# A change to a kernel

A Trainium2 kernel in Tile. Each change is traced through the code before it is run; then its result is given, and at the end why.

## The inputs

From the reference program:

~~~python
D_MODEL = 1024
BATCH = 1
SEQ = 256
DEPTH = 2
PLE_DIM = 256
D_FF = 2816
D_RNN = D_MODEL
RNN_BLOCKS = 16
RNN_BW = D_RNN // RNN_BLOCKS
CONV_W = 4
RG_C = 8.0
N_HEADS = 8
HEAD_DIM = 128
D_ATTN = N_HEADS * HEAD_DIM
Q_BLOCK = 128
N_IN = 2 * D_RNN + 3 * D_ATTN + N_HEADS + 2 * D_MODEL
EPS = 1e-6
GRID_W = 64
CTX_LEN = 256
CONV_WIDTH = 31
CONV_PAD = (CONV_WIDTH - 1) // 2
N_Q_HEADS = 16
N_KV_HEADS = 4
HEAD_DIM_2 = 64
WINDOW = 128
BLOCK = 128
ROPE_BASE = 10000.0
NORM_EPS = 1e-6
N_MOD = 9
N_CONV_LAYERS = (DEPTH + 1) // 2
N_ATTN_LAYERS = DEPTH // 2
Q_DIM = N_Q_HEADS * HEAD_DIM_2
KV_DIM = N_KV_HEADS * HEAD_DIM_2
_drawn_inputs = setup_inputs
def setup_inputs(seed=0):
    out = dict(first_inputs(seed))
    for name, value in second_inputs(seed + 1).items():
        if name != "x":
            out[name + "_2"] = value
    return out
def setup_inputs(seed=0):
    import zlib
    import numpy as np
    out = dict(_drawn_inputs(seed))
    spreads = {}
    factors = {'merge_b': 8.0,
     'rg_ba': 24.613,
     'rg_bx': 8.0,
     'q_norm': 5.802,
     'k_norm': 6.455,
     'ple_norm': 4.62,
     'ple_b_gate': 8.0,
     'conv_pw1_b_2': 8.0,
     'conv_dw_b_2': 5.441,
     'conv_ln_g_2': 2.688,
     'conv_ln_b_2': 7.131,
     'conv_pw2_b_2': 4.57,
     'attn_sink_2': 8.0}
    for name, (base, spread) in spreads.items():
        noise = np.random.default_rng([zlib.crc32(name.encode()), seed]).standard_normal(out[name].shape)
        drawn = base * np.exp(spread * noise) if base else spread * noise
        out[name] = __import__('jax').numpy.asarray(drawn.astype(out[name].dtype))
    for name, factor in factors.items():
        out[name] = (out[name] * factor).astype(out[name].dtype)
    return out
~~~

## The kernel

This version passes the check below. Parts that the changes do not touch are left out, as marked.

~~~python
import math
from contextlib import ExitStack, nullcontext
import numpy as np
import concourse.bass as bass
from concourse import mybir
from concourse._compat import with_exitstack
F32 = mybir.dt.float32
F32R = mybir.dt.float32r
BF16 = mybir.dt.bfloat16
AF = mybir.ActivationFunctionType
ALU = mybir.AluOpType
AX = mybir.AxisListType
PSUM = bass.MemoryType.PSUM
P = 128
D = 1024
KT = 8
S = 256
FF = 2816
FT = 22
EPS = 1e-6
NEG = -1.0e30
RG_C = 8.0
CONVW = 31
CPAD = 15
NPE = 12
BG_IN = 2.2
BG_OUT = 2.6
BG_PLE = 3.0
BG_X = 18.0
WARM = 14
BG_0 = 8.0
RPS = 2
AHEAD = 8
LATE = (7, 8)
NT256 = 6
NT512 = 4
WB = 5
NBIG = 14
ULEN = S + 2 * CPAD
_VSPEC = []
# ... lines 41 to 51 left out
VOFF = {}
NV = 0
# ... lines 54 to 56 left out
NVS = VOFF["ada_b0"][0]
_CSPEC = [("ident", 128), ("tri", 128), ("triT", 128), ("oneh", 8), ("rot", 128), ("cos", 256), ("sin", 256)]
COFF = {}
NC_ = 0
# ... lines 61 to 65 left out
    def put(n, a):
        o, w = COFF[n]
        c[: a.shape[0], o : o + w] = a
# ... lines 69 to 90 left out
def _lay_ffin(w):
    return w.reshape(KT, P, 2, FT, P).transpose(3, 1, 2, 0, 4).reshape(FT, P, 2 * KT * P)
def _lay_ffout(w):
    return w.reshape(FT, P, KT, P).transpose(2, 1, 0, 3).reshape(KT, P, FT * P)
def _lay_cols(w, width):
    n = w.shape[1] // width
    return w.reshape(KT, P, n, width).transpose(2, 1, 0, 3).reshape(n, P, KT * width)
def _lay_ws(w):
    n = w.shape[1] // (2 * P)
    return w.reshape(KT, P, n, 2, P).transpose(2, 1, 3, 0, 4).reshape(n, P, 2 * KT * P)
def _col(v):
    return v.reshape(-1, P).T
def layout(inputs):
# ... lines 104 to 109 left out
    def put(n, x):
        o, w = VOFF[n]
        vec[: x.shape[0], o : o + w] = x
# ... lines 113 to 132 left out
    out["vec"] = vec
    out["cs"] = np.broadcast_to(np.stack([a["c_2"][0], a["c_ctx_2"]]), (P, 2, D))
    out["cst"] = _constants()
    for l in range(2):
# ... lines 137 to 160 left out
        out[f"pT{l}"] = a["p"][l, 0].T.reshape(2, P, S).transpose(1, 0, 2).reshape(P, 2 * S)
        out[f"ada{l}"] = a["ada_w_2"][l].T.reshape(36, 2, P, D).transpose(0, 2, 1, 3)
    w = a["conv_pw1_w_2"][0]
    out["pw1"] = w.reshape(KT, P, 2, KT, P).transpose(3, 1, 2, 0, 4).reshape(KT, P, 2048)
# ... lines 165 to 175 left out
def tile_body(ctx, tc, I, out, stop=None, dbg=None):
    nc = tc.nc
    V, A, G, T = nc.vector, nc.scalar, nc.gpsimd, nc.tensor
    cp = ctx.enter_context(tc.tile_pool(name="cp", bufs=1))
    wp = ctx.enter_context(tc.tile_pool(name="wp", bufs=WB))
    big = ctx.enter_context(tc.tile_pool(name="big", bufs=NBIG))
    tp = ctx.enter_context(tc.tile_pool(name="tp", bufs=2))
    sp = ctx.enter_context(tc.tile_pool(name="sp", bufs=8))
    pm = ctx.enter_context(tc.tile_pool(name="pm", bufs=4, space=PSUM))
    pst = ctx.enter_context(tc.tile_pool(name="pst", bufs=3, space=PSUM))
    pad = ctx.enter_context(tc.tile_pool(name="pad", bufs=1, space=PSUM))
    uid = [0]
    def nm(s):
        uid[0] += 1
        return f"{s}_{uid[0]}"
    X = cp.tile([P, KT, 2 * S], F32, tag="X", name="X")
    vec = cp.tile([P, NVS], F32, tag="vec", name="vec")
    ones = cp.tile([P, P], F32, tag="ones", name="ones")
    V.memset(ones, 1.0)
    nc.sync.dma_start(vec[:, 0:8], I["vec"][:, 0:8])
    raw0 = wp.tile([P, 2048], F32, tag="wraw", name="wraw0", bufs=2)
# ... lines 197 to 200 left out
    def vc(n, j=0, w=1):
        return vec[:, VOFF[n][0] + j : VOFF[n][0] + j + w]
    mhalf = cp.tile([P, 8], F32, tag="mhalf", name="mhalf")
    V.memset(mhalf, -0.5)
    ident = cp.tile([P, P], F32, tag="ident", name="ident")
    identb = cp.tile([P, P], BF16, tag="identb", name="identb")
    tri = cp.tile([P, P], BF16, tag="trib", name="trib")
    triT = cp.tile([P, P], BF16, tag="triTb", name="triTb")
    oneh = cp.tile([40, 8], F32R, tag="onehr", name="onehr")
    def constants():
        nc.sync.dma_start(vec[:, 8:], I["vec"][:, 8:NVS])
        t = bigt([P, NC_])
        nc.sync.dma_start(t, I["cst"])
        c = lambda n: t[:, COFF[n][0] : COFF[n][0] + COFF[n][1]]
        V.tensor_copy(ident, c("ident"))
        V.tensor_copy(identb, c("ident"))
        V.tensor_copy(tri, c("tri"))
        V.tensor_copy(triT, c("triT"))
        V.tensor_copy(oneh, c("oneh")[:40])
    newest = [None, None]
    class Chunk:
        def __init__(self, src, E=2048, raw=None):
            if raw is None:
                raw = wp.tile([P, 2048], F32, tag="wraw", name=nm("wraw"), bufs=2)
                newest[0] = nc.sync.dma_start(raw[:, :E], src).ins
            self.p = []
            for o in range(0, E, 1024):
                e = min(1024, E - o)
                hi = wp.tile([P, 1024], F32R, tag="whi", name=nm("whi"))
                lo = wp.tile([P, 1024], F32R, tag="wlo", name=nm("wlo"))
                A.copy(hi[:, :e], raw[:, o : o + e])
                V.tensor_sub(lo[:, :e], raw[:, o : o + e], hi[:, :e])
                self.p.append((hi, lo))
        def __call__(self, t, w=P):
            hi, lo = self.p[t * w // 1024]
            o = t * w % 1024
            return hi[:, o : o + w], lo[:, o : o + w]
    load = Chunk
    def mm3(o, wh, wl, xh, xl, start, stop):
        T.matmul(o, wh, xh, start=start, stop=False)
        T.matmul(o, wh, xl, start=False, stop=False)
        newest[1] = T.matmul(o, wl, xh, start=False, stop=stop).ins
        return newest[1]
    def after(ins):
        return tc.issue_after(ins) if ins is not None else nullcontext()
    def ps(tag="mm"):
        pool = {"mm": pm, "st": pst, "ad": pad}[tag]
        return pool.tile([P, 512], F32, tag=tag, name=nm("ps" + tag))
    def tmp(w=S, tag=None, dt=F32, bufs=None):
        if tag is None:
            return tp.tile([P, w], dt, tag=f"t{w}", name=nm("tmp"), bufs=NT256 if w == S else NT512)
        return tp.tile([P, w], dt, tag=tag, name=nm("tmp"), bufs=bufs)
    def sm(w=2):
        return sp.tile([P, 8], F32, tag="sm", name=nm("sm"))[:, :w]
    def bigt(shape, dt=F32):
        n = 1
        for s_ in shape[1:]:
            n *= s_
        t = big.tile([P, 2048], dt, tag="big", name=nm("big"))[:, :n]
        if len(shape) == 3:
            t = t.rearrange("p (a b) -> p a b", a=shape[1])
        elif len(shape) == 4:
            t = t.rearrange("p (a b c) -> p a b c", a=shape[1], b=shape[2])
        return t
    class Sq:
        def __init__(self):
            self.n, self.last = 0, []
        def add(self, src):
            if self.n == 0:
                self.acc = tmp(S, "acc", bufs=4)
                G.tensor_tensor(out=self.acc, in0=src, in1=src, op=ALU.mult)
            elif self.n >= KT - 2:
                self.last.append(tmp())
                A.activation(self.last[-1], src, AF.Square)
            else:
                q = tmp()
                G.tensor_tensor(out=q, in0=src, in1=src, op=ALU.mult)
                G.tensor_tensor(out=self.acc, in0=self.acc, in1=q, op=ALU.add)
            self.n += 1
    def rs_cols(sq, inv, eps):
        p_ = ps("st")
        for i, q in enumerate([sq.acc] + sq.last):
            for m in range(2):
                T.matmul(p_[:, m : m + 1], q[:, m * P : (m + 1) * P], ones[:, 0:1], start=i == 0 and m == 0, stop=i == 2 and m == 1)
        return rs_psum(p_, inv, eps)
    def rs_psum(p_, inv, eps):
        v = sm()
        V.tensor_scalar(v, p_[:, 0:2], inv, eps, ALU.mult, ALU.add)
        r = sm()
        G.tensor_tensor(out=r, in0=v, in1=mhalf[:, 0:2], op=ALU.pow)
        return r
    def bcast(r):
        p_ = ps("st")
        for m in range(2):
            T.matmul(p_[:, m * P : (m + 1) * P], r[:, m : m + 1].to_broadcast([P, P]), ident, start=True, stop=True)
        R = tmp(S, "R")
        A.copy(R, p_[:, 0:S])
        return p_[:, 0:S], R
    def stt(o, a, s, b, op0, op1):
        V.scalar_tensor_tensor(o, a, s, b, op0, op1)
    def split(hi, lo, src):
        A.copy(hi, src)
        V.tensor_sub(lo, src, hi)
    class Pre:
        def __init__(self, gain):
            self.gain = gain
            self.h = None
        def add(self, n):
            if self.h is None:
                self.h = bigt([P, KT, S], F32R)
                self.l = bigt([P, KT, S], F32R)
                self.sq = Sq()
            x = X[:, n, 0:S]
            g = vc(self.gain, n)
            A.activation(self.h[:, n, :], x, AF.Copy, scale=g)
            stt(self.l[:, n, :], x, g, self.h[:, n, :], ALU.mult, ALU.subtract)
            self.sq.add(x)
        def done(self):
            self.r = rs_cols(self.sq, 1.0 / D, EPS)
            self.R = bcast(self.r)[1]
            self.Rb = self.R[:, None, :].to_broadcast([P, 2, S])
    def v2(ap):
        return ap.rearrange("p (a b) -> p a b", a=2)
    def gemm_pair(W, hh, hl):
        b = ps()
        ks = [(j, k) for j in range(2) for k in range(KT - 1)] + [(j, KT - 1) for j in range(2)]
        for j, k in ks:
            mm3(b[:, j * S : (j + 1) * S], *W(j * KT + k), hh[:, k, :], hl[:, k, :], j == 0 and k == 0, j == 1 and k == KT - 1)
        return b
    def ffn1st(pre, fi, fo, after, hook, first=None):
# ... lines 331 to 333 left out
        for f in range(FT):
            b = gemm_pair(first if first and f == 0 else load(I[fi][f]), pre.h, pre.l)
            t = tmp(512)
            V.tensor_tensor(out=v2(t), in0=v2(b), in1=pre.Rb, op=ALU.mult)
# ... lines 338 to 341 left out
            split(ah[f // 8][:, f % 8, :], al[f // 8][:, f % 8, :], a)
            hook("in", f)
        for n in range(KT):
            b = ps()
            for r in range(2):
                W = load(I[fo][n, :, r * 11 * P : (r + 1) * 11 * P], 11 * P)
# ... lines 348 to 352 left out
            after.add(n)
            hook("out", n)
    def softplus_table():
        c2 = cp.tile([P, 16], F32, tag="c2", name="c2")
# ... lines 357 to 374 left out
        m2 = cp.tile([P, 16], F32, tag="m2", name="m2")
        V.tensor_scalar(m2, c2, -2.0, None, ALU.mult)
        return c2, m2
    def atanh2(o, w, z, h):
        V.tensor_tensor(out=z, in0=w, in1=w, op=ALU.mult)
        V.tensor_scalar(h, z, 2.0 / 15, None, ALU.mult)
        for c in (13, 11, 9, 7, 5, 3):
            stt(h, h, 2.0 / c, z, ALU.add, ALU.mult)
        stt(o, h, 2.0, w, ALU.add, ALU.mult)
    def mix(l, pre, after):
# ... lines 385 to 389 left out
        em = sp.tile([P, 2], F32, tag="em", name=nm("em"), bufs=1)
        V.tensor_scalar(em, iv, EPS, None, ALU.mult)
        rk = sp.tile([P, 2], F32, tag="rk", name=nm("rk"), bufs=1)
# ... lines 393 to 414 left out
        dc = tp.tile([40, S], F32R, tag="dc", name=nm("dc"), bufs=1)
# ... lines 416 to 425 left out
        hb_a = sp.tile([P, 8], F32, tag="hba", name=nm("hba"), bufs=1)
        hb_x = sp.tile([P, 8], F32, tag="hbx", name=nm("hbx"), bufs=1)
        hmb = sp.tile([P, 16], F32, tag="hmb", name=nm("hmb"), bufs=1)
# ... lines 429 to 451 left out
        def lru_back(n):
            u, t_ = xb[:, n, :], th[:, n, :]
            stt(u, u, -1.0, t_, ALU.mult, ALU.mult)
            V.tensor_tensor_scan(t_, at[:, n, :], u, 0.0, ALU.mult, ALU.add)
# ... lines 456 to 462 left out
        def gemm_tok(W):
            b = ps()
            for m in range(2):
                for k in range(KT):
                    hx, lx = hh[:, k, m * P : (m + 1) * P], hl[:, k, m * P : (m + 1) * P]
                    mm3(b[:, m * S : (m + 1) * S], hx, lx, *W(k, S), k == 0, k == KT - 1)
            return b
# ... lines 470 to 490 left out
        qg = sp.tile([P, 1], F32, tag="qg", name=nm("qg"), bufs=1)
# ... lines 492 to 521 left out
            sm_ = sm()
            A.activation(p_[:, 0:P], s[:, 0:P], AF.Exp, bias=mx[:, 0:1], accum_out=sm_[:, 0:1])
            A.activation(p_[:, P : 3 * P], s[:, P : 3 * P], AF.Exp, bias=mx[:, 1:2], accum_out=sm_[:, 1:2])
            rc = sm()
            V.reciprocal(rc, sm_)
            V.tensor_scalar(p_[:, 0:P], p_[:, 0:P], rc[:, 0:1], None, ALU.mult)
            V.tensor_scalar(p_[:, P : 3 * P], p_[:, P : 3 * P], rc[:, 1:2], None, ALU.mult)
            pt = ps("st")
            for j in range(3):
                T.transpose(pt[:, j * P : (j + 1) * P], p_[:, j * P : (j + 1) * P], ident)
            pT = tmp(512)[:, 0 : 3 * P]
            A.copy(pT, pt[:, 0 : 3 * P])
            o = ps("ad")
            v0, v1 = vt[:, 0, h * P : (h + 1) * P], vt[:, 1, h * P : (h + 1) * P]
            T.matmul(o[:, 0:P], v0, pT[:, 0:P], start=True, stop=True)
            T.matmul(o[:, P:S], v0, pT[:, P:S], start=True, stop=False)
            T.matmul(o[:, P:S], v1, pT[:, S : 3 * P], start=False, stop=True)
            A.copy(oh[:, h, :], o[:, 0:S])
            V.tensor_tensor(out=ol[:, h, :], in0=o[:, 0:S], in1=oh[:, h, :], op=ALU.subtract)
        def rgate(c):
            b = gemm_pair(load(I[f"rgate{l}"][c]), hh, hl)
            t = tmp(512)
            V.tensor_tensor(out=v2(t), in0=v2(b), in1=Rb, op=ALU.mult)
            A.activation(t, t, AF.Gelu_apprx_tanh)
            g = ya[:, 2 * c : 2 * c + 2, :].rearrange("p a b -> p (a b)")
            V.tensor_tensor(out=g, in0=g, in1=t, op=ALU.mult)
            split(yh[:, 2 * c : 2 * c + 2, :].rearrange("p a b -> p (a b)"), yl[:, 2 * c : 2 * c + 2, :].rearrange("p a b -> p (a b)"), g)
        tg = [bigt([P, KT, S]), bigt([P, KT, S])]
        def mgate(i, c):
            b = gemm_pair(load(I[("ga", "gb")[i] + str(l)][c]), hh, hl)
            t = tmp(512)
            V.tensor_tensor(out=v2(t), in0=v2(b), in1=Rb, op=ALU.mult)
            for j in range(2):
                n = 2 * c + j
                A.activation(tg[i][:, n, :], t[:, j * S : (j + 1) * S], AF.Tanh, bias=hmb[:, i * 8 + n : i * 8 + n + 1], scale=0.5)
        for c in range(4):
            head(2 * c)
            mgate(0, c)
            lru_back(2 * c)
            head(2 * c + 1)
            mgate(1, c)
            lru_back(2 * c + 1)
        for c in range(4):
            rgate(c)
        for c in range(4):
            b = gemm_pair(load(I[f"watt{l}"][c]), oh, ol)
            g = tg[1][:, 2 * c : 2 * c + 2, :].rearrange("p a b -> p (a b)")
            stt(g, g, 1.0, b, ALU.add, ALU.mult)
        mh = bigt([P, KT, S], F32R)
        ml = bigt([P, KT, S], F32R)
        for c in range(4):
            b = gemm_pair(load(I[f"wrnn{l}"][c]), yh, yl)
            g0 = tg[0][:, 2 * c : 2 * c + 2, :].rearrange("p a b -> p (a b)")
            g1 = tg[1][:, 2 * c : 2 * c + 2, :].rearrange("p a b -> p (a b)")
            stt(g0, g0, 1.0, b, ALU.add, ALU.mult)
            V.tensor_tensor(out=g0, in0=g0, in1=g1, op=ALU.add)
            split(mh[:, 2 * c : 2 * c + 2, :].rearrange("p a b -> p (a b)"), ml[:, 2 * c : 2 * c + 2, :].rearrange("p a b -> p (a b)"), g0)
        for c in range(4):
            b = gemm_pair(load(I[f"wo{l}"][c]), mh, ml)
            for j in range(2):
                x = X[:, 2 * c + j, 0:S]
                stt(x, b[:, j * S : (j + 1) * S], 0.5, x, ALU.mult, ALU.add)
                after.add(2 * c + j)
    def ple(l, pre, after, hook):
        pre.done()
        praw = tmp(512)
        nc.sync.dma_start(praw, I[f"pT{l}"])
        phl = bigt([P, 4, S], F32R)
        ph, pl = phl[:, 0:2, :], phl[:, 2:4, :]
        split(ph.rearrange("p a b -> p (a b)"), pl.rearrange("p a b -> p (a b)"), praw)
        hb = sp.tile([P, 8], F32, tag="hba", name=nm("hba"), bufs=1)
        V.tensor_scalar(hb, vc(f"ple_b{l}", 0, 8), 0.5, None, ALU.mult)
        W = load(I[f"pp{l}"])
        pj = bigt([P, KT, S])
        for c in range(4):
            q = ps()
            for j in range(2):
                for k in range(2):
                    mm3(q[:, j * S : (j + 1) * S], *W((2 * c + j) * 2 + k), ph[:, k, :], pl[:, k, :], k == 0, k == 1)
            A.copy(pj[:, 2 * c : 2 * c + 2, :].rearrange("p a b -> p (a b)"), q)
        for c in range(4):
            b = gemm_pair(load(I[f"pg{l}"][c]), pre.h, pre.l)
            t = tmp(512)
            V.tensor_tensor(out=v2(t), in0=v2(b), in1=pre.Rb, op=ALU.mult)
            for j in range(2):
                n = 2 * c + j
                tj = t[:, j * S : (j + 1) * S]
                A.activation(tj, tj, AF.Tanh, bias=hb[:, n : n + 1], scale=0.5)
                stt(tj, tj, 1.0, pj[:, n, :], ALU.add, ALU.mult)
                x = X[:, n, 0:S]
                stt(x, tj, 0.5, x, ALU.mult, ALU.add)
                after.add(n)
            hook("ple", c)
    mods = cp.tile([P, 2, 72, 2], F32, tag="mods", name="mods")
    class Modulation:
        def __init__(self):
            self.todo = [(l, g) for l in range(2) for g in range(36)]
            self.cs = self.here = self.made = None
        def begin(self):
            self.cs = bigt([P, 2, D])
            with after(newest[0]):
                nc.sync.dma_start(self.cs, I["cs"])
            A.activation(self.cs, self.cs, AF.Silu)
        def step(self, l, more=True):
            if self.made:
                raw, o = self.made
                for i in range(2):
                    A.activation(raw[:, i], raw[:, i], AF.Copy, accum_out=o[:, i, 0:1])
                self.made = None
            if self.here:
                raw, o = self.made = self.here
                for i in range(2):
                    junk = tp.tile([P, D], BF16, tag="junk", name=nm("junk"), bufs=1)
                    V.scalar_tensor_tensor(junk, raw[:, i], 1.0, self.cs[:, 1], ALU.mult, ALU.mult, accum_out=o[:, i, 1:2])
                    G.tensor_tensor(out=raw[:, i], in0=raw[:, i], in1=self.cs[:, 0], op=ALU.mult)
                self.here = None
            if more and self.todo and self.todo[0][0] == l:
                g = self.todo.pop(0)[1]
                raw = bigt([P, 2, D])
                with after(newest[0]):
                    nc.sync.dma_start(raw, I[f"ada{l}"][g])
                self.here = raw, mods[:, l, 2 * g : 2 * g + 2, :]
        def end(self, l):
            while self.here or self.made:
                self.step(l, False)
            if not self.todo or self.todo[0][0] != l:
                bias = tmp()[:, 0:72]
                o = VOFF[f"ada_b{l}"][0]
                nc.sync.dma_start(bias, I["vec"][:, o : o + 72])
                V.tensor_tensor(out=mods[:, l], in0=mods[:, l], in1=bias[:, :, None].to_broadcast([P, 72, 2]), op=ALU.add)
    ada = Modulation()
    class Closing:
        def __init__(self):
            self.sq, self.gq = Sq(), Sq()
        def add(self, n):
            x = X[:, n, 0:S]
            self.sq.add(x)
            g = vc("final_norm", n)
            if n == 0:
                self.ga = tmp(S, "acc", bufs=4)
                A.activation(self.ga, x, AF.Square, scale=g)
            else:
                q = tmp()
                A.activation(q, x, AF.Square, scale=g)
                V.tensor_tensor(out=self.ga, in0=self.ga, in1=q, op=ALU.add)
        def cols(self):
            r1 = rs_cols(self.sq, 1.0 / D, EPS)
            p_ = ps("st")
            for m in range(2):
                T.matmul(p_[:, m : m + 1], self.ga[:, m * P : (m + 1) * P], ones[:, 0:1], start=True, stop=True)
            v, r12 = sm(), sm()
            V.tensor_tensor(out=v, in0=r1, in1=r1, op=ALU.mult)
            stt(v, p_[:, 0:2], 1.0 / D, v, ALU.mult, ALU.mult)
            V.tensor_scalar(v, v, EPS, None, ALU.add)
            G.tensor_tensor(out=r12, in0=v, in1=mhalf[:, 0:2], op=ALU.pow)
            V.tensor_tensor(out=r12, in0=r12, in1=r1, op=ALU.mult)
            return r1, r12
    def col(s):
        return slice(s * S, (s + 1) * S)
    def prepare(l):
        for i in range(3):
            sc = mods[:, l, 24 * i + 8 : 24 * i + 16, :]
            stt(sc, sc, 1.0, vc(f"norm_g{l}", 8 * i, 8)[:, :, None].to_broadcast([P, 8, 2]), ALU.add, ALU.mult)
            if i != 1:
                gt = mods[:, l, 24 * i + 16 : 24 * i + 24, :]
                V.tensor_scalar(gt, gt, 0.5, None, ALU.mult)
    def mod(l, i, what, n, s):
        j = 24 * i + 8 * what + n
        return mods[:, l, j, s : s + 1]
    class Act:
        def __init__(self, nt=KT, streams=(0, 1)):
            w = S * len(streams)
            self.o, self.per = streams[0] * S, 2048 // w
            self.hs, self.ls = [[bigt([P, self.per, w], F32R) for _ in range(-(-nt // self.per))] for _ in range(2)]
        def h(self, n, c):
            return self.hs[n // self.per][:, n % self.per, c.start - self.o : c.stop - self.o]
        def l(self, n, c):
            return self.ls[n // self.per][:, n % self.per, c.start - self.o : c.stop - self.o]
    def modnorm(l, i, s, r, H, gain=None):
        Rs = bcast(r)
        for n in range(KT):
            t = tmp()
            g = mod(l, i, 1, n, s) if gain is None else gain[:, n : n + 1]
            stt(t, X[:, n, col(s)], g, Rs[n >= RPS], ALU.mult, ALU.mult)
            A.activation(H.h(n, col(s)), t, AF.Identity, bias=mod(l, i, 0, n, s))
            stt(H.l(n, col(s)), t, mod(l, i, 0, n, s), H.h(n, col(s)), ALU.add, ALU.subtract)
    class After:
        def __init__(self):
            self.sq = [Sq(), Sq()]
        def add(self, n, s):
            self.sq[s].add(X[:, n, col(s)])
        def r(self, s):
            return rs_cols(self.sq[s], 1.0 / D, EPS)
    BOTH = slice(0, 2 * S)
    def pair_s(Ws, H, s, tag="mm"):
        bs = [ps(tag) for _ in Ws]
        js = [(i, j) for i in range(len(Ws)) for j in range(2)]
        order = [(k, q) for k in range(KT) for q in js] if len(Ws) > 1 else [(k, q) for q in js for k in range(KT)]
        for k, (i, j) in order:
            mm3(bs[i][:, j * S : (j + 1) * S], *Ws[i](j * KT + k), H.h(k, col(s)), H.l(k, col(s)), k == 0 and j == 0, k == KT - 1 and j == 1)
        return bs
    def pair_j(W, H):
        bs = [ps(), ps()]
        for j, b in enumerate(bs):
            for k in range(KT):
                mm3(b, *W(j * KT + k), H.h(k, BOTH), H.l(k, BOTH), k == 0, k == KT - 1)
        return bs
    def no_hook(*_):
        pass
    class Feed:
        def __init__(self, l, i, fi, fo):
            self.l, self.i, self.fi, self.fo = l, i, I[fi], I[fo]
        def ins(self, a, f0, f1, H, streams, hook=no_hook, f=None):
            both = len(streams) == 2
            f = f0 if f is None else f
            def use(f, c, g, u):
                t = tmp(512)[:, : c.stop - c.start] if both else tmp()
                A.activation(t, g, AF.Silu)
                V.tensor_tensor(out=t, in0=t, in1=u, op=ALU.mult)
                split(a.h(f - f0, c), a.l(f - f0, c), t)
            while f < f1:
                m = 2 if f == 0 and f1 > 1 else 1
                if m == 2 or not both:
                    Ws = [load(self.fi[f + q]) for q in range(m)]
                    for s in streams[::-1]:
                        for q, b in enumerate(pair_s(Ws, H, s)):
                            use(f + q, col(s), b[:, 0:S], b[:, S:512])
                else:
                    use(f, BOTH, *pair_j(load(self.fi[f]), H))
                f += m
                hook("in", f)
        def outs(self, a, f0, f1, streams, after=None, hook=no_hook, tail=None):
            both = len(streams) == 2
            nf = f1 - f0
            cuts = [(0, nf)] if nf <= 16 else [(0, 11), (11, nf)]
            n = 0
            while n < KT:
                m = 2 if n == 6 and after and both else 1
                Ws = [[load(self.fo[n + e, :, (f0 + p) * P : (f0 + q) * P], (q - p) * P) for p, q in cuts] for e in range(m)]
                for c in [BOTH] if both and m == 1 else [col(s) for s in streams[::-1]]:
                    for e in range(m):
                        b = ps()
                        for j in range(nf):
                            W, o = (Ws[e][0], 0) if j < cuts[0][1] else (Ws[e][1], cuts[1][0])
                            mm3(b[:, 0 : c.stop - c.start], *W(j - o), a.h(j, c), a.l(j, c), j == 0, j == nf - 1)
                        for s in streams[::-1]:
                            if c.start <= s * S < c.stop:
                                x = X[:, n + e, col(s)]
                                stt(x, b[:, s * S - c.start : s * S - c.start + S], mod(self.l, self.i, 2, n + e, s), x, ALU.mult, ALU.add)
                                if after:
                                    after.add(n + e, s)
                    if m == 2 and tail and c.start:
                        tail()
                n += m
                hook("out", n)
        def run(self, H, after, streams, hook=no_hook, tail=None):
            cut = (0, 11, FT) if len(streams) == 2 else (0, FT)
            for f0, f1 in zip(cut, cut[1:]):
                a = Act(f1 - f0, streams)
                self.ins(a, f0, f1, H, streams, hook)
                self.outs(a, f0, f1, streams, after if f1 == FT else None, hook, tail)
    class Conformer:
        def __init__(self, l, s, npe):
            self.l, self.s, self.npe = l, s, npe
            self.C = bigt([P, KT, S])
        def front(self, H):
            s, npe = self.s, self.npe
            self.acc = tmp(S, "acc", bufs=4)
            U = {}
            Uhl = bigt([P, 3, 2, ULEN], F32R) if npe else None
            self.marks = marks = {}
            def head(n):
                with after(marks.get(n - 2)):
                    b = pair_s([load(I["pw1"][n])], H, s)[0]
                t = tmp()
                A.activation(t, b[:, S:512], AF.Sigmoid, bias=vc("pw1_b", 8 + n))
                u = U[n] = tp.tile([P, ULEN], F32, tag="U", name=nm("U"), bufs=2)
                G.memset(u[:, 0:CPAD], 0.0)
                G.memset(u[:, CPAD + S : ULEN], 0.0)
                stt(u[:, CPAD : CPAD + S], b[:, 0:S], vc("pw1_b", n), t, ALU.add, ALU.mult)
                if not npe:
                    return
                Us = Uhl[:, n % 3]
                split(Us[:, 0], Us[:, 1], u)
                whl = sp.tile([P, 2, npe], F32, tag="whl", name=nm("whl"), bufs=2)
                dw = vc("dw_w", n * CONVW, npe)
                A.copy(whl[:, 0].bitcast(F32R), dw)
                V.tensor_tensor(out=whl[:, 1], in0=dw, in1=whl[:, 0], op=ALU.subtract)
                pc = ps("st")
                for j in range(npe):
                    dg = tp.tile([P, 2, P], F32R, tag="t256", name=nm("dg"), bufs=NT256)
                    A.activation(dg[:, 0, :], ident, AF.Copy, scale=whl[:, 0, j : j + 1])
                    G.tensor_scalar(dg[:, 1, :], ident, whl[:, 1, j : j + 1], None, ALU.mult)
                    marks[n] = mm3(pc[:, 0:S], dg[:, 0, :], dg[:, 1, :], Us[:, 0, j : j + S], Us[:, 1, j : j + S], j == 0, j == npe - 1)
                A.activation(self.C[:, n, :], pc[:, 0:S], AF.Identity, bias=vc("dw_b", n))
            head(0)
            yield 2.8
            for n in range(KT):
                if n + 1 < KT:
                    head(n + 1)
                    yield 2.8
                c, u = self.C[:, n, :], U.pop(n)
                w = lambda j: vc("dw_w", n * CONVW + j)
                if not npe:
                    V.tensor_scalar(c, u[:, 0:S], w(0), vc("dw_b", n), ALU.mult, ALU.add)
                for j in range(npe or 1, CONVW):
                    stt(c, u[:, j : j + S], w(j), c, ALU.mult, ALU.add)
                    yield 0.4
                if n == 0:
                    G.tensor_copy(self.acc, c)
                elif n < KT - 1:
                    G.tensor_tensor(out=self.acc, in0=self.acc, in1=c, op=ALU.add)
        def norm(self):
            s, C = self.s, self.C
            p_ = ps("st")
            T.matmul(p_[:, 0:S], ones, self.acc, start=True, stop=False)
            self.marks[KT] = T.matmul(p_[:, 0:S], ones, C[:, KT - 1, :], start=False, stop=True).ins
            mu = tmp()
            A.activation(mu, p_[:, 0:S], AF.Copy, scale=1.0 / D)
            pv = ps("st")
            for n in range(KT):
                c = C[:, n, :]
                V.tensor_tensor(out=c, in0=c, in1=mu, op=ALU.subtract)
                q = tmp()
                A.activation(q, c, AF.Square)
                for m in range(2):
                    T.matmul(pv[:, m : m + 1], q[:, m * P : (m + 1) * P], ones[:, 0:1], start=n == 0 and m == 0, stop=n == KT - 1 and m == 1)
            R = bcast(rs_psum(pv, 1.0 / D, EPS))[1]
            self.Z = Act(KT, (s,))
            for n in range(KT):
                c = C[:, n, :]
                stt(c, c, vc("ln_g", n), R, ALU.mult, ALU.mult)
                A.activation(c, c, AF.Silu, bias=vc("ln_b", n))
                split(self.Z.h(n, col(s)), self.Z.l(n, col(s)), c)
        def back(self, after, parts=((0, 1), (2,), (3,))):
            l, s = self.l, self.s
            for cs_ in parts:
                for c, b in zip(cs_, pair_s([load(I["pw2"][c]) for c in cs_], self.Z, s)):
                    for j in range(2):
                        n = 2 * c + j
                        t = tmp()
                        A.activation(t, b[:, j * S : (j + 1) * S], AF.Identity, scale=mod(l, 1, 2, n, s), bias=bg2[:, n, s : s + 1])
                        x = X[:, n, col(s)]
                        V.tensor_tensor(out=x, in0=x, in1=t, op=ALU.add)
                        after.add(n, s)
    def attend(l, H, after):
        xs = col(0)
        aux = big.tile([P, 2048], F32, tag="big", name=nm("big"))
        nc.sync.dma_start(aux[:, 0:640], I["cst"][:, COFF["rot"][0] :])
        rot, cos, sin = aux[:, 0:P], aux[:, P : P + S], aux[:, P + S : 640]
        kT = aux[:, 640:1664].rearrange("p (a b) -> p a b", a=2)
        half = (slice(0, 64), slice(64, P))
        vt = bigt([P, 4, 256])
        Wv, Wk = load(I["av"][0]), load(I["ak"][0])
        def keys_values(h):
            b = ps()
            for m in range(2):
                tb = slice((2 * h + m) * P, (2 * h + m + 1) * P)
                for k in range(KT):
                    mm3(b[:, m * S : (m + 1) * S], H.h(k, tb), H.l(k, tb), *Wv(k, S), k == 0, k == KT - 1)
            A.copy(vt[:, 2 * h : 2 * h + 2, :].rearrange("p a b -> p (a b)"), b)
            return pair_s([Wk], H, h)[0]
        b = keys_values(1)
        for t in range(2):
            A.copy(kT[:, t, P : 3 * P], b[:, t * S : (t + 1) * S])
        def rope(dst, src, scale):
            t, u = tmp(512), tmp(512)
            A.activation(t, src, AF.Copy, scale=scale)
            pr = ps("st")
            T.matmul(pr, rot, t, start=True, stop=True)
            G.tensor_tensor(out=v2(t), in0=v2(t), in1=cos[:, None, :].to_broadcast([P, 2, S]), op=ALU.mult)
            V.tensor_tensor(out=v2(u), in0=v2(pr), in1=sin[:, None, :].to_broadcast([P, 2, S]), op=ALU.mult)
            r = lambda x: x.rearrange("p (a b c) -> p a b c", a=2, b=2)
            V.tensor_tensor(out=dst, in0=r(t), in1=r(u), op=ALU.add)
        rope(kT.rearrange("p a (b c) -> p a b c", c=P)[:, :, ::3, :], keys_values(0), 1.0)
        kh = bigt([P, 2, 2, 512], F32R)
        kl = bigt([P, 2, 512], F32R)
        for t in range(2):
            for f in range(2):
                for to in (f, 1 - f):
                    A.copy(kh[half[to], t, f, :], kT[half[f], t])
                V.tensor_tensor(out=kl[half[f], t], in0=kT[half[f], t], in1=kh[half[f], t, f, :], op=ALU.subtract)
        qs = [bigt([P, KT, S], F32R) for _ in range(2)]
        o = Act(KT, (0,))
        heads = [h for t in range(8) for h in (8 * (t // 4) + t % 4, 8 * (t // 4) + 4 + t % 4)]
        def queries(c):
            b = pair_s([load(I["aq"][c])], H, 0, "st" if c == 3 else "mm")[0]
            q = tmp(512)
            rope(q.rearrange("p (a b c) -> p a b c", a=2, b=2), b, 0.125)
            q = v2(q)
            for f in range(2):
                n = slice(2 * c, 2 * c + 2)
                A.copy(qs[f][half[f], n, :], q[half[f]])
                V.tensor_tensor(out=qs[f][half[1 - f], n, :], in0=q[half[f]], in1=qs[f][half[f], n, :], op=ALU.subtract)
        def scores(h):
            t, f = h // 2, h % 2
            sink = vc("sink", heads[h])
            mx, su, es, ng = sm(), sm(), sm(), sm()
            ss, pr = [], []
            for qb in range(2):
                m = slice(3 * P, 4 * P) if qb == 0 else slice(0, P)
                qc = slice(qb * P, (qb + 1) * P)
                b = ps("mm")
                T.matmul(b, qs[f][:, t, qc], kh[:, t // 4, f, :], start=True, stop=False)
                T.matmul(b[:, m], identb, tri if qb == 0 else triT, start=False, stop=False)
                T.matmul(b, qs[f][half[f], t, qc], kl[half[f], t // 4, :], start=False, stop=True)
                V.tensor_reduce(mx[:, qb : qb + 1], b, AX.X, ALU.max)
                ss.append(b)
            V.tensor_scalar(ng, mx, sink, -1.0, ALU.max, ALU.mult)
            yield
            for qb in range(2):
                pr.append(tmp(512))
                A.activation(pr[qb], ss[qb], AF.Exp, bias=ng[:, qb : qb + 1], accum_out=su[:, qb : qb + 1])
            A.activation(es, ng, AF.Exp, bias=sink)
            yield
            V.tensor_tensor(out=su, in0=su, in1=es, op=ALU.add)
            V.reciprocal(su, su)
            for qb in range(2):
                V.tensor_scalar(pr[qb], pr[qb], su[:, qb : qb + 1], None, ALU.mult)
            yield pr
        def turn(pr, pp):
            for hk in range(2):
                pt = ps("st")
                for kb in range(2):
                    for qb in range(2):
                        T.transpose(pt[:, kb * S + qb * P : kb * S + (qb + 1) * P], pr[qb][:, (2 * hk + kb) * P : (2 * hk + kb + 1) * P], ident)
                A.copy(pp[:, hk, :], pt)
        def values(t, pair):
            ob = ps("ad")
            for kb in range(4):
                for f in range(2):
                    kv = 2 * (t // 4) + f
                    T.matmul(ob[half[f], 0:S], vt[:, (0, 2, 3, 1)[kb], kv * 64 : kv * 64 + 64], pair[f][:, kb // 2, (kb % 2) * S : (kb % 2 + 1) * S], start=kb == 0, stop=kb == 3, tile_position=(0, 64 * f))
            split(o.h(t, xs), o.l(t, xs), ob[:, xs])
        queries(0)
        queries(1)
        queries(2)
        N = 2 * KT
        g = {h: scores(h) for h in range(N)}
        for h in range(2):
            next(g[h])
        queries(3)
        next(g[0])
        next(g[1])
        pr = next(g[0])
        for h in range(N):
            if h + 2 < N:
                next(g[h + 2])
            nx = next(g[h + 1]) if h + 1 < N else None
            if h % 2 == 0:
                pp = bigt([P, 2, 2, 512])
            turn(pr, pp[:, h % 2])
            if h + 2 < N:
                next(g[h + 2])
            if h % 2:
                values(h // 2, [pp[:, 0], pp[:, 1]])
            pr = nx
        for c in range(4):
            b = pair_s([load(I["ao"][c])], o, 0)[0]
            for j in range(2):
                n = 2 * c + j
                x = X[:, n, xs]
                stt(x, b[:, j * S : (j + 1) * S], mod(l, 1, 2, n, 0), x, ALU.mult, ALU.add)
                after.add(n, 0)
    def dump(s=0):
        for n in range(KT):
            nc.sync.dma_start(out[:, n, :], X[:, n, col(s)])
    warm = pst.tile([P, 512], F32, tag="st", name="warm")
    A.activation(sm(1), ones[:, 0:1], AF.Silu)
    for _ in range(WARM):
        T.matmul(warm[:, 0:P], ones, ones, start=True, stop=True)
    pre = Pre("ffn1_norm0")
    for n in range(KT):
        pre.add(n)
    first = Chunk(None, raw=raw0)
    constants()
    c2, m2 = softplus_table()
    class Background:
        def __init__(self):
            self.q, self.credit = [], 0.0
        def run(self, us):
            self.credit += us
            while self.q and self.credit > 0:
                c = next(self.q[0], None)
                if c is None:
                    self.q.pop(0)
                else:
                    self.credit -= c
            if not self.q:
                self.credit = 0.0
    back = Background()
    SLACK = {"in": BG_IN, "out": BG_OUT, "ple": BG_PLE}
    def hook_ada(l):
        def hook(kind, i):
            if (kind, i) == ("in", 0):
                ada.begin()
            elif kind == "in" and i % 3:
                ada.step(l)
            elif kind == "out" and i < KT - 1:
                ada.step(l, i < KT - 3)
                if i == KT - 2:
                    ada.end(l)
        return hook
    def hook_b0(kind, i):
        hook_ada(0)(kind, i)
        if (kind, i) == ("in", 3):
            nc.sync.dma_start(X[:, :, S : 2 * S], I["ctx0"])
        if (kind, i) == ("in", 7):
            c = After()
            for n in range(KT):
                c.add(n, 1)
            V.tensor_copy(rctx, c.r(1))
    def hook_bg(kind, i):
        back.run(SLACK[kind])
    def hook_x(kind, i):
        back.run(SLACK[kind])
        hook_ada(1)(kind, i)
    def ctx_norm(cv):
        cv.norm()
        yield 10.0
    rctx = sp.tile([P, 2], F32, tag="rctx", name="rctx", bufs=1)
    bg2 = cp.tile([P, 8, 2], F32, tag="bg2", name="bg2")
    for l in range(2):
        p1 = Pre(f"mix_norm{l}")
        ffn1st(pre, f"fi_a{l}", f"fo_a{l}", p1, hook_bg if l else hook_ada(0), None if l else first)
        if stop == f"ffn1_{l}":
            return dump()
        p2 = Pre(f"ffn2_norm{l}")
        mix(l, p1, p2)
        if stop == f"mix_{l}":
            return dump()
        p3 = Pre(f"ple_norm{l}")
        ffn1st(p2, f"fi_b{l}", f"fo_b{l}", p3, hook_bg if l else hook_b0)
        if stop == f"ffn2_{l}":
            return dump()
        pre = Closing() if l else Pre("ffn1_norm1")
        if l == 0:
            prepare(0)
            V.tensor_tensor(out=bg2, in0=mods[:, 0, 40:48, :], in1=vc("pw2_b", 0, 8)[:, :, None].to_broadcast([P, 8, 2]), op=ALU.mult)
            H = Act(KT, (1,))
            modnorm(0, 0, 1, rctx, H)
        ple(l, p3, pre, hook_bg)
        if stop == f"ple_{l}":
            return dump()
        if l == 0:
            cur = After()
            Feed(0, 0, "fi_c0", "fo_c0").run(H, cur, (1,), hook_ada(1))
            if stop == "b2ffn1c_0":
                return dump(1)
            H = Act(KT, (1,))
            modnorm(0, 1, 1, cur.r(1), H)
            cc_ = Conformer(0, 1, 0)
            back.q += [cc_.front(H), ctx_norm(cc_)]
    H = Act(KT, (0,))
    r1, r12 = pre.cols()
    gg = sp.tile([P, 8], F32, tag="gg", name="gg", bufs=1)
    V.tensor_tensor(out=gg, in0=vc("final_norm", 0, 8), in1=mods[:, 0, 8:16, 0], op=ALU.mult)
    modnorm(0, 0, 0, r12, H, gain=gg)
    R = bcast(r1)[1]
    for n in range(KT):
        x = X[:, n, col(0)]
        stt(x, x, vc("final_norm", n), R, ALU.mult, ALU.mult)
    if stop == "first":
        return dump()
    back.run(1e9)
    nxt = After()
    cc_.back(nxt, ((0, 1),))
    cur = After()
    Feed(0, 0, "fi_c0", "fo_c0").run(H, cur, (0,), hook_x)
    if stop == "b2ffn1_0":
        return dump()
    H = Act(KT, (0,))
    modnorm(0, 1, 0, cur.r(0), H)
    cx = Conformer(0, 0, NPE)
    back.q.append(cx.front(H))
    back.run(BG_0)
    cc_.back(nxt, ((2,), (3,)))
    Hc = Act(KT, (1,))
    V.tensor_copy(rctx, nxt.r(1))
    modnorm(0, 2, 1, rctx, Hc)
    ff = Feed(0, 2, "fi_d0", "fo_d0")
    a = Act(AHEAD)
    for f in range(AHEAD):
        late = f - (AHEAD - len(LATE))
        if late < 0:
            back.run(BG_X)
        elif late == 0:
            back.run(1e9)
            cx.norm()
        with after(cx.marks[LATE[late]] if late >= 0 else None):
            ff.ins(a, 0, f + 1, Hc, (1,), f=f)
    cx.back(nxt)
    if stop in ("b2mid_0", "b2midc_0"):
        return dump("c" in stop)
    H = Act()
    modnorm(0, 2, 0, nxt.r(0), H)
    modnorm(0, 2, 1, rctx, H)
    nxt = After()
    ff.ins(a, 0, AHEAD, H, (0,))
    ff.outs(a, 0, AHEAD, (0, 1))
    a = Act(FT - AHEAD)
    ff.ins(a, AHEAD, FT, H, (0, 1))
    prepare(1)
    H = Act()
    ff.outs(a, AHEAD, FT, (0, 1), nxt, no_hook, lambda: modnorm(1, 0, 1, nxt.r(1), H))
    if stop in ("b2ffn2_0", "b2ffn2c_0"):
        return dump("c" in stop)
    modnorm(1, 0, 0, nxt.r(0), H)
    cur = After()
    H2 = []
    def tail():
        H2.append(Act())
        modnorm(1, 1, 1, cur.r(1), H2[0])
    Feed(1, 0, "fi_c1", "fo_c1").run(H, cur, (0, 1), tail=tail)
    if stop in ("b2ffn1_1", "b2ffn1c_1"):
        return dump("c" in stop)
    H = H2[0]
    modnorm(1, 1, 0, cur.r(0), H)
    nxt = After()
    attend(1, H, nxt)
    if stop == "b2mid_1":
        return dump()
    H = Act(KT, (0,))
    modnorm(1, 2, 0, nxt.r(0), H)
    nxt = After()
    Feed(1, 2, "fi_d1", "fo_d1").run(H, nxt, (0,))
    R = bcast(nxt.r(0))[0]
# ... lines 1149 to 1153 left out
_OUT = (P, KT, S)
def kernel(**inputs):
# ... lines 1156 to 1160 left out
    I = {n: nc.dram_tensor(n, a.shape, mybir.dt.from_np(a.dtype), kind="ExternalInput").ap() for n, a in arrays.items()}
    out = nc.dram_tensor("out", _OUT, F32, kind="ExternalOutput").ap()
# ... lines 1163 to 1168 left out
~~~

## The check

Each version is built for the chip and then run in the instruction-level simulator with its race detector on. The run must end, and the outputs must be finite and agree with the reference within bounds. A version can fail by a data race, a semaphore race, a deadlock, NaN or inf, wrong values, a read of memory that it has not written, or a refusal by the build. The simulator fills memory that was never written with NaN and refuses most reads of bytes that still belong to an earlier tile. Tile gives a tile its slot at its first write; tiles of one tag take their slots in the order in which the code first writes them, while other ready work may be reordered; a deadlock over slots is found when the kernel is built.

## Change 1, to the kernel above

~~~diff
--- before.py
+++ after.py
@@ -644,6 +644,7 @@
         def end(self, l):
             while self.here or self.made:
                 self.step(l, False)
+            self.cs = None
             if not self.todo or self.todo[0][0] != l:
                 bias = tmp()[:, 0:72]
                 o = VOFF[f"ada_b{l}"][0]
@@ -1013,11 +1014,13 @@
     SLACK = {"in": BG_IN, "out": BG_OUT, "ple": BG_PLE}
     def hook_ada(l):
         def hook(kind, i):
-            if (kind, i) == ("in", 0):
+            if (kind, i) == ("out", KT - 1):
+                return
+            if ada.cs is None:
                 ada.begin()
             elif kind == "in" and i % 3:
                 ada.step(l)
-            elif kind == "out" and i < KT - 1:
+            elif kind == "out":
                 ada.step(l, i < KT - 3)
                 if i == KT - 2:
                     ada.end(l)
~~~

### Trace

1. The diff, hunk by hunk.
 - `Modulation.end` gains `self.cs = None`, after its drain loop. This changes only a Python reference to the `big` tile allocated by `begin`.
 - In `hook_ada`, `("out", 7)` now returns at once.
 - `begin` now runs when `ada.cs is None`, where it used to run at `("in", 0)`.
 - The out branch loses `i < KT - 1`. The buffers touched are `cs` and the `raw` tiles (tag `big`, 14 slots), and `mods[:, l, 2g:2g+2, :]`.

2. Does any pending step use the dropped `cs`? Only the `if self.here:` branch of `step` reads it, and `while self.here or self.made` empties both before the new line. Tracing the tail in `ffn1st`: i=4 pops a group, i=5 moves it to `made`, i=6 reduces it, and `end` has nothing left. No access goes through `None`. Closed.

3. First `ffn1st`, `hook_ada(0)`. The call `hook("in", f)` runs with f=0..21. At f=0 `cs` is None, so `begin` runs. Steps follow at f=1, 2, 4, 5, ... 20, which is 14. Out i=0..4 pops 5 more; i=5 and 6 pop none. 19 of the 36 groups of l=0 are taken, then `end` sets None. Out 7 returns, so no stray `begin`. Same as before the change.

4. Second `ffn1st`, `hook_b0`. At f=0 `begin` runs again, and 17 groups are left against 19 chances, so l=0 empties. `self.todo[0][0] == l` stops pops of l=1. At i=6 `todo[0][0]` is 1, not 0, so the bias is added to `mods[:, 0]`. l=0 is whole. Closed.

5. Do the `Feed` runs call the hook with the same indices? `Feed.ins` does `f += m` and then `hook("in", f)`. With f=0 and f1=22, m=2, so the first call is `("in", 2)`; the calls are 2, 3, ... 22, never 0. `outs` does `n += m; hook("out", n)` with m=1 for one stream, so the calls are 1..8.

6. Context `Feed`, `hook_ada(1)`. Before the change, `cs` survived from `hook_b0` and ("in", 2) was a step: 2, 4, 5, 7, 8, 10, 11, 13, 14, 16, 17, 19, 20, 22 make 14 pops, and out 1..4 make 4, so 18. After it, `cs` is None at ("in", 2): `begin` takes the branch and its `elif` skips the step. That leaves 13 + 4 = 17 pops. At out 6 `end` sets None; out 7 returns; out 8 is not `KT - 1`, so `begin` runs and leaves a new `cs`.

7. Main-stream `Feed`, `hook_x`, which calls `hook_ada(1)`. `cs` from out 8 is live, so ("in", 2) steps: 14 + 4 = 18 pops. The total for l=1 is 17 + 18 = 35, against 18 + 18 = 36 before. Group 35 stays in `todo`. At out 6 `end(1)` finds `todo[0][0] == 1`, so the bias of layer 1 is not added either. Out 8 begins once more, a tile nobody uses.

8. Who else writes `mods[:, 1, 70:72, :]`? Before `prepare(1)`, only `accum_out=o[:, i, ...]` with g=35, and the whole-layer bias add, which is skipped. `mods` lives in `cp` with bufs=1, under its own tag, so no earlier tile lent it bytes. Those columns keep the NaN fill.

9. First reader: `prepare(1)` at i=2 takes `gt = mods[:, l, 64:72, :]` into `V.tensor_scalar(gt, gt, 0.5, ...)`. This multiplies NaN by 0.5 in columns 70 and 71. Later `mod(1, 2, 2, 6..7, 0)` is the gate of the last feed-forward, so X tiles 6 and 7 become NaN and reach the output norm.

10. Could slots deadlock first? Between `hook_b0` and the context `Feed` one fewer `big` tile is held. From out 8 to `hook_x` one `cs` is held, as before. The final `cs` ends with its Silu. `after(newest[0])` points at an earlier DMA on the same queue, so no backward edge appears. Nothing new waits in a ring. Closed.

11. Races: `cs` goes from a DMA to an in-place `A.activation`, both tracked by tile dependencies. Closed.

12. Ranking: the missing bias alone would give wrong finite numbers, but the unwritten columns 70 and 71 are certain on every schedule and are filled with NaN. The read at `prepare(1)` could also be named an unwritten read; because the fill makes it NaN rather than a refusal over another tile's bytes, NaN on the way is the forecast.

Verdict before the run: it produces NaN or inf (chance of passing: 3 in 100).

### Result

The version read memory that it had not written, or went out of bounds.

~~~text
RuntimeError: Attempt to read data for sbuf tensor mods_98 (id: 16) accessed memory that's partially uninitialized
~~~

## Trying a fix

Steps 6 to 8 found it: the read of `mods_98` (id 16) that the message calls partially uninitialized rests on group 35, left in `todo` after 17 + 18 pops. The shifted `Feed` indices cost the ("in", 2) step and let ("out", 8) begin a stray `cs`; both need mending.

~~~diff
--- before.py
+++ after.py
@@ -1015,9 +1015,9 @@
     def hook_ada(l):
         def hook(kind, i):
-            if (kind, i) == ("out", KT - 1):
+            if kind == "out" and i >= KT - 1:
                 return
             if ada.cs is None:
                 ada.begin()
-            elif kind == "in" and i % 3:
+            if kind == "in" and i % 3:
                 ada.step(l)
             elif kind == "out":
~~~

Each `Feed` now begins at ("in", 2) and still steps there, so layer 1 pops 18 + 18 = 36 groups and its bias is added. In `ffn1st`, index 0 still only begins. The new risk is slots: at ("in", 2) of the context `Feed` about eight `big` tiles live; the later peak of H 2, `pre` 2, `a` 6, `cs` 1 and raws 3 is 14 of 14, as before the change. A pass is likely. Chance of passing: 91 in 100.

The patched version passed the check.

The pass confirms that the failing read is gone; it does not single out either of the patch's two edits. By the printed code the patch cures the shortage: the second `if` alone restores 18 + 18 pops, while `i >= KT - 1` alone would leave 17 + 17. The guard removes the stray begins at out 8, which the change's release of `cs` wants. Nothing of the change is given up. The patched version was not run on a chip.

## Why change 1 failed

A hook that tests a state acts at the first call that finds the state, whatever the index of that call. `Feed` increments before it calls, so in the context `Feed`, which starts with `cs` at None, that call is ("in", 2), which is also a popping index; an `if`/`elif` chain then trades a group for the begin. Before change 1, `begin` was tied to ("in", 0), which `Feed` never sends, and the `cs` of `hook_b0` lived on, so ("in", 2) kept its group.

The refusal is the check's rule. By the code a chip (not run) would be harmed: unwritten bytes become gates, and layer 1 lacks its bias.

The trace in hindsight. The trace had the cause right but not the kind of failure: it expected NaN, and the checker refused the read itself. Steps 6 and 7 decided it, and both recount correctly; step 9 names the likely reader.

Step 12 is false in "the fill makes it NaN rather than a refusal over another tile's bytes": the message refuses a read of `mods` bytes that were never written. The NaN that step 9 has follow, in X tiles 6 and 7 and in the output norm, did not come about either, because the run ended at the read.

The second fault, the skipped bias, is absent from the patched version, where `todo` is empty at the second `end(1)`. The failing version was built and reached the simulator, and a deadlock over slots is found at the build, so step 10 is right that there is none. Its run ended at this read, so step 11, on races, is not settled by it.

To carry over. When a hook's trigger changes from an exact index to a state test, list the indices each caller really sends and recount the work items to the last one. A call that now starts something may have done a unit of work before.
